# A change to a kernel

A Trainium2 kernel in raw Bass. Each change is traced through the code before it is run; then its result is given, and at the end why.

## The inputs

From the reference program:

~~~python
D_MODEL = 1024
BATCH = 1
SEQ = 512
DEPTH = 1
DEC_BATCH = 8
DEC_SEQ = 1
PAST_LEN = 1024
PAGE_SIZE = 128
MIX_WIDTH = D_MODEL
RWKV_WIDTH = MIX_WIDTH // 2
RWKV_HEAD = 64
RWKV_HEADS = RWKV_WIDTH // RWKV_HEAD
W_LORA = 64
A_LORA = 64
G_LORA = 128
RWKV_COLS = 3 * RWKV_WIDTH + W_LORA + A_LORA + G_LORA
SWA_WIDTH = MIX_WIDTH - RWKV_WIDTH
SWA_HEAD = 64
SWA_HEADS = SWA_WIDTH // SWA_HEAD
SWA_KV_HEADS = 2
KV_WIDTH = SWA_KV_HEADS * SWA_HEAD
SWA_COLS = SWA_WIDTH + 2 * KV_WIDTH
IN_COLS = RWKV_COLS + SWA_COLS
WINDOW = 128
BLOCK = 128
ROPE_THETA = 10000.0
MEM_TOKENS = 256
X_HEADS = 4
X_HEAD = 128
X_WIDTH = X_HEADS * X_HEAD
N_GROUPS = 4
EXPERTS_PER_GROUP = 8
TOP_K = 2
EXPERT_HIDDEN = 128
NORM_EPS = 1e-5
GN_EPS = 64e-5
L2_EPS = 1e-12
kernel_name = 'hymba_rwkv7_swa_sink_hmoe_step'
F32 = jnp.float32
~~~

The reference program's inputs, by name, type and shape:

~~~text
x_prompt: float32 [1, 512, 1024]
x_sample: float32 [8, 1, 1024]
mem_prompt: float32 [1, 256, 1024]
state_rwkv_shift: float32 [1, 8, 1792]
state_rwkv_wkv: float32 [1, 8, 8, 64, 64]
cache_swa_k: float32 [1, 8, 128, 2, 64]
cache_swa_v: float32 [1, 8, 128, 2, 64]
cache_mem_k: float32 [1, 8, 256, 4, 128]
cache_mem_v: float32 [1, 8, 256, 4, 128]
norm_mix: float32 [1, 1024]
w_in: float32 [1, 1024, 2560]
mu_shift: float32 [1, 1792]
w_decay0: float32 [1, 512]
w_decay_up: float32 [1, 64, 512]
a0: float32 [1, 512]
w_a_up: float32 [1, 64, 512]
w_g_up: float32 [1, 128, 512]
k_k: float32 [1, 512]
k_a: float32 [1, 512]
r_k: float32 [1, 8, 64]
ln_x_w: float32 [1, 512]
ln_x_b: float32 [1, 512]
attn_sink: float32 [1, 8]
w_out: float32 [1, 1024, 1024]
norm_cross: float32 [1, 1024]
norm_mem: float32 [1, 1024]
w_cq: float32 [1, 1024, 512]
w_ck: float32 [1, 1024, 512]
w_cv: float32 [1, 1024, 512]
w_co: float32 [1, 512, 1024]
norm_ffn: float32 [1, 1024]
w_group_router: float32 [1, 1024, 4]
b_group_router: float32 [1, 4]
w_expert_router: float32 [1, 1024, 32]
b_expert_router: float32 [1, 32]
w_exp_gate: float32 [1, 4, 8, 1024, 128]
w_exp_up: float32 [1, 4, 8, 1024, 128]
w_exp_down: float32 [1, 4, 8, 128, 1024]
norm_final: float32 [1024]
~~~

## The kernel

This version passes the check below. Parts that the changes do not touch are left out, as marked.

~~~python
from contextlib import ExitStack
import numpy as np
import concourse.bass as bass
from concourse import mybir
F32 = mybir.dt.float32
I32 = mybir.dt.int32
U32 = mybir.dt.uint32
ALU = mybir.AluOpType
ACT = mybir.ActivationFunctionType
X = mybir.AxisListType.X
P = 128
D = 1024
KD = D // P
SEQ = 512
NS = 8
NT = SEQ + NS
HALF = NT // 2
TILES = SEQ // P
# ... lines 19 to 23 left out
RW = 14
# ... lines 25 to 30 left out
L2_EPS = 1e-12
KAPPA = float(np.exp(-0.5))
NEG = -1e30
# ... lines 34 to 44 stand in the diff
FRONT_ORDER = [("proj", 12), ("proj", 13), ("proj", 14), ("lora_in", 0), ("proj", 15), ("mT", 0), ("lora", 0), ("mem", 0),
               ("proj", 4), ("proj", 5), ("proj", 6), ("proj", 7), ("proj", 0), ("pre", 0), ("proj", 1), ("pre", 1),
               ("sums", 0), ("post", 0), ("proj", 2), ("sums", 1), ("pre", 2), ("post", 1), ("proj", 3), ("proj", 8),
               ("sums", 2), ("pre", 3), ("post", 2), ("proj", 9), ("proj", 10), ("sums", 3), ("post", 3),
               ("proj", 11), ("proj", 16), ("proj", 17), ("proj", 18), ("proj", 19)]
RECUR_ORDER = [("tok", 0, 0), ("AB", 0, 0), ("AB", 0, 1), ("N0", 0, 0), ("level", 0, 0), ("level", 0, 1),
               ("sample", 0, 0)] + [("level", 0, k) for k in range(2, 6)] + [("fin", 0, 0)]
for _t in range(1, TILES):
    RECUR_ORDER += [("tok", _t, 0), ("U", _t - 1, 0)] + [("sample", 0, 1)] * (_t == 1) + \
# ... lines 54 to 67 left out
def tile_rows(t):
    return P if t < TILES else NS
def bank_plan():
# ... lines 71 to 87 left out
    for what, t, n in RECUR_ORDER:
# ... lines 89 to 96 left out
        else:
            g += {"tok": [(("tok", t, i), "a") for i in range(3)],
# ... lines 99 to 107 left out
                  "vk": [(("vtok",), "a"), (("kvout",), "a")],
# ... lines 109 to 135 left out
def small_kernel(nc, A, O):
    plan = bank_plan()
    place = {key: n for n, (key, _) in enumerate(plan)}
    rank, count = {}, {"v": 0, "a": 0}
    for key, e in plan:
        count[e] += 1
        rank[key] = (e, count[e])
# ... lines 143 to 149 stand in the diff
                start = at["_end"]
                at["_end"] = start + words
            at[name] = start
            return arena[:, start:start + words]
        at["_end"] = 0
# ... lines 155 to 158 left out
        tri = region("tri", P)
        sel = region("sel", 5 * P).rearrange("p (a t) -> p a t", a=5)
        cosT = region("cosT", NT)
        sinT = region("sinT", NT)
        misc = region("misc", MISC)
# ... lines 164 to 174 left out
        shiftS = region("shiftS", RW * NS).rearrange("p (j n) -> p j n", j=RW)
        PC = region("PC", 32).rearrange("p (c n) -> p c n", c=4)
        wS = region("wS", 32).rearrange("p (c n) -> p c n", c=4)
        hA = region("hA", KD * NT).rearrange("p (k n) -> p k n", k=KD)
        hB = region("hB", KD * NT).rearrange("p (k n) -> p k n", k=KD)
        ring = [region(f"ring{i}", 4096) for i in range(3)]
        PR = region("PR", RW * (NT + 1)).rearrange("p (j n) -> p j n", j=RW)
        SQ = region("SQ", SW * NT).rearrange("p (j n) -> p j n", j=SW)
        B0 = region("B0", 4 * NT).rearrange("p (c n) -> p c n", c=4)
        B1 = region("B1", 4 * NT).rearrange("p (c n) -> p c n", c=4)
        xreg = region("x", 5 * D)
        x = xreg.rearrange("p (t n) -> p t n", t=5)
# ... lines 187 to 193 stand in the diff
        junk = arena[:, at["B0"]:at["B0"] + D]
        prow = arena[:, at["B0"] + 1100:at["B0"] + 1100 + P]
        srow = arena[:, at["B1"]:at["B1"] + RCOLS]
        sg = arena[:, at["x"]:at["x"] + 2080].rearrange("p (c n) -> p c n", c=4)
        aa = arena[:, at["x"] + 2080:at["x"] + 4160].rearrange("p (c n) -> p c n", c=4)
        reset = arena[:, at["x"] + 4160:at["x"] + 4160 + SEQ]
        tmp = [arena[:, at["x"] + 4672 + i * NT:at["x"] + 4672 + (i + 1) * NT] for i in range(9)]
        assert at["x"] + 4672 + 9 * NT <= at["_end"] and at["tokV"] == at["x"] + 5 * D
# ... lines 202 to 204 left out
        Xi = arena[:, at["x"]:at["x"] + 1024].rearrange("p (h t) -> p h t", h=H)
        Mi = [arena[:, at["x"] + 1024 * (1 + i):at["x"] + 1024 * (2 + i)].rearrange("p (h t) -> p h t", h=H)
              for i in range(2)]
        Ni = [arena[:, at["x"] + 1024 * (3 + i):at["x"] + 1024 * (4 + i)].rearrange("p (h t) -> p h t", h=H)
# ... lines 209 to 217 left out
        SS = arena[:, at["hB"] + 2080:at["hB"] + 2080 + 2048].rearrange("p (i j) -> p i j", i=32)
# ... lines 219 to 223 left out
        svt6 = ring[0][0:NS, 0:3072].rearrange("p (a n) -> p a n", a=6)
        ysr = ring[1][0:NS, 512:1024]
        shiftO = arena[0:9, at["tokV"]:at["tokV"] + RCOLS]
        wkvO = ring[1][0:64, 0:512]
        RK = [hA.rearrange("p k n -> p (k n)")[:, i * NT:(i + 1) * NT] for i in range(2)]
        hAf = arena[:, at["hA"]:at["hA"] + KD * NT]
        vtok = hAf[:, 1040:1552].rearrange("p (t n) -> p t n", t=4)
        PTa = hAf[:, 1552:3600].rearrange("p (h a q) -> p h a q", h=H, a=2)
        PTc = arena[:, at["tokV"]:at["tokV"] + 1024].rearrange("p (h a q) -> p h a q", h=XH, a=2)
        kvO = hAf[:, 3600:3984]
        Sm = [ring[2][:, 2048 * i:2048 * (i + 1)] for i in range(2)]
        ropeT = lora[:, 0:HALF]
        SmW = [arena[:, at[f"B{1 - i}"]:at[f"B{1 - i}"] + 2048] for i in range(2)]
        ysq = ring[2][:, 0:4 * NT].rearrange("p (c n) -> p c n", c=4)
        ydev = B0
        Kc = arena[:, at["tokV"]:at["tokV"] + 1024].rearrange("p (b n) -> p b n", b=NS)
        Vc = arena[:, at["tokV"] + 1024:at["tokV"] + 2048].rearrange("p (b n) -> p b n", b=NS)
        kTs = STr[:, 0:1024].rearrange("p (b s) -> p b s", b=NS)
        QD = STr[:, 1024:1088].rearrange("p (b c e) -> p b c e", b=NS, c=4)
        sT = STr[:, 2048:2048 + 64]
        pTs = STr[:, 2112:2112 + 64]
        xn = [arena[:, at["PR"] + i * D:at["PR"] + (i + 1) * D] for i in range(2)]
        kv_ring = [arena[:, at["PR"] + (2 + i) * 1024:at["PR"] + (3 + i) * 1024].rearrange("p (a n) -> p a n", a=2)
# ... lines 247 to 249 left out
            return kv_ring[b] if b < 4 else late[b - 4]
        KT = [arena[:, at["B1"] + i * 1024:at["B1"] + (i + 1) * 1024].rearrange("p (h a s) -> p h a s", h=XH, a=2)
              for i in range(2)]
# ... lines 253 to 261 stand in the diff
        NW = len(wslots)
        we = [arena[:, w:w + 3072].rearrange("p (a n) -> p a n", a=3) for w in wslots]
        xg = [arena[:, at["hA"] + i * D:at["hA"] + (i + 1) * D] for i in range(NB3)]
        yb = [arena[0:BS, at["B0"] + i * D:at["B0"] + (i + 1) * D] for i in range(NB3)]
        xTe = [arena[:, at["PR"] + 6 * D + i * KD * BS:at["PR"] + 6 * D + (i + 1) * KD * BS]
               .rearrange("p (k n) -> p k n", k=KD) for i in range(2)]
        silu, act_f = [arena[:, at["maskAB"] + i * P:at["maskAB"] + (i + 1) * P] for i in range(2)]
        silu, act_e = silu[0:BS], act_f[0:BS]
        actT = arena[:, at["maskAB"] + 2 * P:at["maskAB"] + 2 * P + BS]
        gfin = arena[:, at["tokV"] + 1024:at["tokV"] + 2048]
        wr = STr[:, 256:256 + KD * 36].rearrange("p (k n) -> p k n", k=KD)
        rbias = STr[:, 544:580]
        ydt = [arena[:, at["ring0"] + i * 2048:at["ring0"] + (i + 1) * 2048].rearrange("p (j n) -> p j n", j=2)
               for i in range(5)]
        hBf = arena[:, at["hB"]:at["hB"] + KD * NT]
        off = [0]
        def route_region(n, dt=None):
            v = hBf[:, off[0]:off[0] + n]
            off[0] += n
            return v if dt is None else v.bitcast(dt)
        T5 = TILES + 1
        Lg = route_region(T5 * 36).rearrange("p (t n) -> p t n", t=T5)
        Le = route_region(T5 * NE).rearrange("p (t n) -> p t n", t=T5)
        Ta = route_region(T5 * NE).rearrange("p (t n) -> p t n", t=T5)
        oh = [route_region(T5 * NE).rearrange("p (t n) -> p t n", t=T5) for _ in range(2)]
        ohg = route_region(T5 * 4).rearrange("p (t n) -> p t n", t=T5)
        Mk = route_region(T5 * NE).rearrange("p (t n) -> p t n", t=T5)
        RC = route_region(6 * NE)
# ... lines 290 to 304 stand in the diff
        ids = [route_region(1, I32)[0:BS] for _ in range(NB3)]
        onesm = route_region(P)
        scrap = route_region(5)
        assert off[0] <= KD * NT
# ... lines 309 to 315 stand in the diff
        evac = {"v": sem("emptied_by_vector"), "a": sem("emptied_by_scalar")}
        s_const = sem("constants_loaded")
        s_par = sem("params_loaded")
# ... lines 319 to 353 left out
        s_cache = sem("window_rows_loaded")
        s_newkv = sem("new_window_rows_written")
# ... lines 356 to 363 left out
        s_rope = sem("keys_rotated")
        s_rw = sem("router_weights_loaded")
        s_hn = [sem(f"normed_rows_written{i}") for i in range(2)]
# ... lines 367 to 377 stand in the diff
        s_wd = [sem(f"down_loaded{i}") for i in range(NW)]
        s_osc = sem("beyond_rows_scattered")
        s_free = sem("beyond_block_may_start")
# ... lines 381 to 402 left out
        s_kvw = sem("prompt_window_rows_written")
# ... lines 404 to 415 left out
        def done(eng, key):
            e, k = rank[key]
            eng.wait_ge(evac[e], k)
# ... lines 419 to 425 left out
        block = ctx.enter_context(nc.Block())
        w_in = A["w_in"][0].rearrange("(p k) n -> p k n", k=KD)
        loads = []
        for i, grp in enumerate((3, "w_ck", "w_cv", 1, 0, 2, 4)):
# ... lines 430 to 440 left out
        for key, s, _, _ in loads:
# ... lines 442 to 451 left out
        def _(sp):
# ... lines 453 to 461 left out
            sp.dma_start(srow[0:NS, :], A["state_rwkv_shift"][0]).then_inc(s_par, 16)
            for i, name in enumerate(("norm_mix", "norm_mem", "norm_cross", "norm_ffn")):
# ... lines 464 to 466 left out
            sp.dma_start(x[0:NS, 4, :], A["x_sample"][:, 0, :]).then_inc(s_x[4], 16)
            for i in range(3):
                key, s, src, k = loads[i]
                sp.dma_start(weights(key, k), src).then_inc(s_w[s], 16)
                if i == 0:
                    sp.dma_start(arena[:, P:at["gains"]], c[:, P:at["gains"]]).then_inc(s_const, 16)
                    sp.dma_start(memX, A["mem_prompt"][0].rearrange("(t p) n -> p t n", p=P)).then_inc(s_mem, 16)
                    sp.dma_start(lora[0:64, :], A["w_decay_up"][0]).then_inc(s_const, 16)
                    sp.dma_start(lora[64:128, :], A["w_a_up"][0]).then_inc(s_const, 16)
                    sp.dma_start(gup, A["w_g_up"][0]).then_inc(s_const, 16)
            row = A["attn_sink"]
            sp.dma_start(sinks[:, 0:H], bass.AP(row.tensor, row.offset, [[0, P], [1, H]])).then_inc(s_sink, 16)
            sp.dma_start(sinks[0:64, H:H + 1], bass.AP(row.tensor, row.offset, [[0, NS], [1, H], [1, 1]])) \
# ... lines 480 to 486 left out
            sp.dma_start(O["prompt_mem_k"][0, 0].rearrange("(t p) h d -> p t (h d)", p=P), mkS).then_inc(s_mout, 16)
            done(sp, ("mv", 1))
            sp.dma_start(O["prompt_mem_v"][0, 0].rearrange("(t p) h d -> p t (h d)", p=P), mv).then_inc(s_mout, 16)
            done(sp, ("shift_out", 3))
            sp.dma_start(O["prompt_shift"][0], shiftO[0:1, :]).then_inc(s_shout, 16)
            sp.dma_start(O["sample_shift"][0], shiftO[1:9, :]).then_inc(s_shout, 16)
            for kv in "kv":
                sp.dma_start(O[f"sample_swa_{kv}"][0, :, 0:P - 1], A[f"cache_swa_{kv}"][0, :, 1:P]) \
# ... lines 495 to 502 left out
            for a in range(5):
                src = vec_d[a].rearrange("b (h j) -> (b h) j", j=HD)
                src = bass.AP(src.tensor, src.offset, [[HD, NS * H], [0, 2], [1, HD]])
# ... lines 506 to 508 left out
            sp.dma_start(O["sample_wkv"][0].rearrange("b h (u i) j -> (b h u) (i j)", u=2),
# ... lines 510 to 513 left out
            sp.wait_ge(full, place[("Y", 2)] + 1)
            sp.dma_start(ysr, ys_d).then_inc(s_ysl, 16)
            sp.wait_ge(full, place[("WT", 3)] + 1)
# ... lines 517 to 525 stand in the diff
            done(sp, ("ysT",))
            for i in range(n_early, n_early + 2):
                key, s, src, k = loads[i]
# ... lines 529 to 545 stand in the diff
            sp.wait_ge(s_fin, 1)
            for b in range(4):
                memory_load("k", b, kv_ring[b], s_kvr[b])
# ... lines 549 to 553 left out
            for b in range(4, NS):
                if b == 6:
                    for m in range(4, NS):
# ... lines 557 to 565 left out
            sp.dma_start(rbias[:, 0:4], bass.AP(b1.tensor, b1.offset, [[0, P], [1, 4]])).then_inc(s_rw, 16)
            sp.dma_start(rbias[:, 4:36], bass.AP(b2.tensor, b2.offset, [[0, P], [1, NE]])).then_inc(s_rw, 16)
            sp.dma_start(gfin, bass.AP(b3.tensor, b3.offset, [[0, P], [1, D]])).then_inc(s_rw, 16)
# ... lines 569 to 571 left out
            def load_expert(i, e, gu, dn):
                sp.dma_start(we[i][:, 0, :], wge[bass.ds(e, 1)].rearrange("a p n -> (a p) n")).then_inc(gu, 16)
                sp.dma_start(we[i][:, 1, :], wue[bass.ds(e, 1)].rearrange("a p n -> (a p) n")).then_inc(gu, 16)
                sp.dma_start(we[i][:, 2, :], wde[bass.ds(e, 1)].rearrange("a p n -> (a p) n")).then_inc(dn, 16)
            for t in range(T5):
# ... lines 577 to 584 stand in the diff
            sp.wait_ge(s_hn[0], 48)
            sp.wait_ge(s_hn[1], 32)
# ... lines 587 to 594 stand in the diff
                    sp.wait_ge(s_eid, 1)
                    load_expert(i, it * NW + i, s_wgu[i], s_wd[i])
            for i in range(NB3):
# ... lines 598 to 600 left out
            with sp.If(beyond > 0):
                with sp.Fori(0, OVER) as n:
                    sp.wait_ge(s_free, n + 1)
                    sp.wait_ge(s_eid, 1)
                    e = sp.value_load(eidI[0:1, bass.ds(n, 1)], min_val=0, max_val=NE - 1)
# ... lines 606 to 610 left out
            for t in range(T5):
                R = tile_rows(t)
                sp.dma_start(ydt[t][0:R, :, :], prow_d[t * P:t * P + R]).then_inc(s_yl[t], 16)
            for t in range(T5):
                R = tile_rows(t)
                sp.wait_ge(s_res, t + 1)
                dst = O["y_prompt"][0, t * P:(t + 1) * P, :] if t < TILES else O["y_sample"][:, 0, :]
                sp.dma_start(dst, x[0:R, t, :]).then_inc(s_out, 16)
            sp.wait_ge(s_out, 16 * (2 + T5))
        @block.gpsimd
        def _(pool):
# ... lines 622 to 624 left out
            for n in range(NCH):
                cols = slice(n * CH, (n + 1) * CH)
                inv = small[:, 8:40].rearrange("p (c n) -> p c n", c=4)[:, :, n:n + 1].to_broadcast([P, 4, CH])
# ... lines 628 to 631 left out
            def link(ins):
                chained[0] += 1
                ins.then_inc(s_pch, 1)
                pool.wait_ge(s_pch, chained[0])
            tt = pool.tensor_tensor
            pool.wait_ge(s_svl, 16 * 7)
            a_, b_, k_, w_, r_ = [sv[:, i, :].unsqueeze(1).to_broadcast([P, 32, HD]) for i in range(5)]
            tt(Stmp, SS, a_, ALU.mult).then_inc(s_sa, 1)
            link(tt(SS, SS, w_, ALU.mult))
            pool.wait_ge(s_ssa, 1)
            link(tt(Stmp, b_, ssa.unsqueeze(2).to_broadcast([P, 32, HD]), ALU.mult))
# ... lines 643 to 656 stand in the diff
            def wait(sem, value):
                pool.wait_ge(sem, value)
                pool.wait_ge(s_idx, 1)
# ... lines 660 to 665 left out
            def gather(i, b):
                pool.tensor_copy(idg[i], tokI[0:BS, bass.ds(b, 1)]).then_inc(s_idc, 1)
            def scatter_index(i, b):
                pool.tensor_copy(ids[i], pidI[0:BS, bass.ds(b, 1)]).then_inc(s_idc, 1)
            def start_gather(i, signal=None):
                pool.indirect_dma_start(xg[i][0:BS], None, hn_d, bass.IndirectOffsetOnAxis(idg[i].bitcast(U32), 0),
                                        bounds_check=NT - 1, oob_is_err=False).then_inc(signal or s_gx[i], 16)
            def start_scatter(i):
                pool.indirect_dma_start(pair_d, bass.IndirectOffsetOnAxis(ids[i].bitcast(U32), 0), yb[i], None,
                                        bounds_check=PAIRS_E - 1, oob_is_err=False).then_inc(s_ys[i], 16)
# ... lines 676 to 702 left out
            with pool.If(beyond > 0):
                pool.memset(scrap, 0.0).then_inc(s_free, 1)
                with pool.Fori(0, OVER) as n:
                    wait(s_free, n + 1)
                    pool.tensor_copy(idg[0], tokI[0:BS, bass.ds(n + NE, 1)]).then_inc(s_idc, 1)
                    pool.tensor_copy(ids[0], pidI[0:BS, bass.ds(n + NE, 1)]).then_inc(s_idc, 1)
# ... lines 709 to 712 left out
                    pool.indirect_dma_start(pair_d, bass.IndirectOffsetOnAxis(ids[0].bitcast(U32), 0), yb[0], None,
                                            bounds_check=PAIRS_E - 1, oob_is_err=False).then_inc(s_osc, 16)
# ... lines 715 to 718 left out
        def _(pe):
            last = [None]
            def mm(out, lhsT, rhs, start=True, stop=True):
                last[0] = pe.matmul(out, lhsT, rhs, start=start, stop=stop, skip_group_check=True)
            def tr(out, in_):
                n = in_.shape[0]
                last[0] = pe.transpose(out, in_, ident[0:n, 0:n])
# ... lines 726 to 764 left out
            def lora_products():
                pe.wait_ge(s_const, 64)
# ... lines 767 to 1027 left out
            pe.wait_ge(s_cache, 64)
# ... lines 1029 to 1102 left out
            def prompt_values(t):
# ... lines 1104 to 1113 left out
                for h in range(XH):
                    for a in range(2):
                        mm(o[:, h * P:(h + 1) * P], mv[:, a, h * P:(h + 1) * P], PTc[:, h, a, :], a == 0, a == 1)
                close()
            def keys_T(b):
                pe.wait_ge(s_kvr[b % 4], 16 * (b // 4 + 1))
                for st in range(2):
                    o = reuse(pe, ("ckT", b, st))
                    for h in range(XH):
                        tr(o[:, h * P:(h + 1) * P], kv_ring[b % 4][:, st, h * P:(h + 1) * P])
                    close()
            def sample_scores(b):
                done(pe, ("ckT", b, 1))
                o = reuse(pe, ("cs", b))
                for st in range(2):
                    for h in range(XH):
                        mm(o[:, 4 * st + h:4 * st + h + 1], KT[b % 2][:, h, st, :], qT[:, h, SEQ + b:SEQ + b + 1])
# ... lines 1131 to 1135 left out
            for st in range(2):
                tr(o[0:32, st * P:(st + 1) * P], csS[:, st, :])
# ... lines 1138 to 1140 left out
            for st in range(2):
                tr(o[:, st * 32:(st + 1) * 32], Sm[1][0:32, st * P:(st + 1) * P])
# ... lines 1143 to 1145 left out
            for b in range(NS):
# ... lines 1147 to 1150 left out
                for h in range(XH):
                    for st in range(2):
                        mm(o[:, 4 * b + h:4 * b + h + 1], values_of(b)[:, st, h * P:(h + 1) * P],
# ... lines 1154 to 1158 left out
            for t in range(TILES + 1):
                R = tile_rows(t)
                for n in range(2):
                    o = reuse(pe, ("wc", t, n))
                    for h in range(XH):
                        mm(o[0:R, :], yT[:, h, t * P:t * P + R], weights(("w_co",), 4)[:, h, n * 512:(n + 1) * 512],
# ... lines 1165 to 1169 left out
            for t in range(T5):
                R = tile_rows(t)
                o = reuse(pe, ("route", t))
                for k in range(KD):
                    mm(o[0:R, 0:36], hA[:, k, t * P:t * P + R], wr[:, k, :], k == 0, k == KD - 1)
# ... lines 1175 to 1188 stand in the diff
            bY = [banks[4], banks[5]]
            def rows_T(i, b, r):
                pe.wait_ge(s_gx[i % NB3], r * 32 + (i // NB3 * 16 + 16))
# ... lines 1192 to 1258 left out
        def _(act):
            chain = [0]
            def link(ins):
                chain[0] += 1
                ins.then_inc(a_ch, 1)
                act.wait_ge(a_ch, chain[0])
# ... lines 1265 to 1280 left out
            def projected(key, o):
                _, j, s = key
                dst = PR[:, j, 1 + s * HALF:1 + (s + 1) * HALF] if j < RW else SQ[:, j - RW, s * HALF:(s + 1) * HALF]
                return act.copy(dst, o[:, 0:HALF])
            def lora_sigmoid(key, o):
                name, c, s = key
                dst, bias = (sg, "w_decay0") if name == "lora_w" else (aa, "a0")
# ... lines 1288 to 1294 left out
            for what, n in FRONT_ORDER:
                if what == "proj":
                    from_psum([("proj", n, s) for s in range(2)], projected)
                elif what == "lora_in":
                    act.wait_ge(s_mix, 2)
                    link(act.activation(PR[0:64, 12, 1:1 + NT], PR[0:64, 12, 1:1 + NT], ACT.Tanh))
                    act.activation(PR[:, 13, 1:1 + NT], PR[:, 13, 1:1 + NT], ACT.Sigmoid).then_inc(s_act, 1)
# ... lines 1302 to 1321 left out
            for i in range(6):
                o = filled(act, ("svec", i))
                act.copy(svt6[:, i, :], o[0:NS, :]).then_inc(evac["a"], 1)
# ... lines 1325 to 1339 left out
            for what, t, n in RECUR_ORDER:
                if what == "vk":
                    o = filled(act, ("vtok",))
                    act.copy(vtok, o[:, :].rearrange("p (t n) -> p t n", t=4)).then_inc(evac["a"], 1)
                    o = filled(act, ("kvout",))
                    link(act.copy(kvO[:, 0:P], o[:, 0:P]))
                    act.copy(kvO[0:NS, P:3 * P], o[0:NS, P:3 * P]).then_inc(evac["a"], 1)
# ... lines 1347 to 1428 left out
            act.activation(Ta[:, :, 0:4], Ta[:, :, 0:4], ACT.Exp).then_inc(s_exp2, 1)
# ... lines 1430 to 1465 left out
        def _(dve):
            chain = [0]
            def link(ins):
                chain[0] += 1
                ins.then_inc(v_ch, 1)
                dve.wait_ge(v_ch, chain[0])
            tt, ts, stt = dve.tensor_tensor, dve.tensor_scalar, dve.scalar_tensor_tensor
# ... lines 1473 to 1478 left out
            dve.tensor_copy(shiftS, o[:, 0:RW * NS].rearrange("p (j n) -> p j n", j=RW)).then_inc(evac["v"], 1)
            def first_rows(t):
# ... lines 1481 to 1485 left out
                ts(rows, rows, ms, None, ALU.mult).then_inc(s_xn, 1)
# ... lines 1487 to 1521 left out
            def before_sums(c, mixed):
# ... lines 1523 to 1530 left out
                stt(B1[:, c, :], R_, pcol("r_k", c), K_, ALU.mult, ALU.mult).then_inc(s_rk, 1)
# ... lines 1532 to 1577 left out
            def softmax(n, rows, heads, W, sink):
# ... lines 1579 to 1585 left out
                ts(neg, mx, -1.0, None, ALU.mult).then_inc(s_max, 1)
            def normalise(n, rows, heads, W, sink):
# ... lines 1588 to 1594 left out
                tt(sm, sm, sums.unsqueeze(2).to_broadcast([rows, heads, W]), ALU.mult).then_inc(s_prob, 1)
# ... lines 1596 to 1606 left out
            for what, t, n in RECUR_ORDER:
                hs = slice(n * HALF, (n + 1) * HALF)
                if what == "sample" and n == 0:
                    dve.wait_ge(s_sa, 1)
                    dve.tensor_reduce(ssa, Stmp, X, ALU.add).then_inc(s_ssa, 1)
                elif what == "sample":
                    dve.wait_ge(s_ss, 1)
                    link(tt(Stmp, SS, sv[:, 4, :].unsqueeze(1).to_broadcast([P, 32, HD]), ALU.mult))
                    dve.tensor_reduce(sy, Stmp, X, ALU.add).then_inc(s_ss, 1)
# ... lines 1616 to 1665 left out
                elif what == "fin":
                    for key, dst in (("akv", akv), ("G", Gt)):
                        o = filled(dve, (key, t))
                        dve.tensor_copy(dst, o[:, :]).then_inc(evac["v"], 1)
# ... lines 1670 to 1709 left out
            for g in range(2):
                o = filled(dve, ("ss", g))
                dve.tensor_copy(sT.rearrange("p (b g m) -> p b g m", b=NS, g=2)[:, :, g, :],
                                o[:, 0:32].rearrange("p (b m) -> p b m", b=NS)).then_inc(evac["v"], 1)
            o = filled(dve, ("ssT",))
            ts(SmW[0][0:64, 0:P], o[0:64, 0:P], HD ** -0.5, None, ALU.mult).then_inc(evac["v"], 1)
# ... lines 1716 to 1731 left out
            def residual(key, first, gi, hkey):
# ... lines 1733 to 1740 left out
                for t in range(TILES + 1):
# ... lines 1742 to 1749 left out
                    ts(xn[t % 2][0:R, :], x[0:R, t, :], ms, None, ALU.mult).then_inc(s_xn2, 1)
# ... lines 1751 to 1753 left out
            def gained(hkey, t, gi):
                R = tile_rows(t)
                for i in range(2):
                    o = filled(dve, (hkey, t, i))
                    g = gains[:, gi, 4 * i:4 * i + 4].unsqueeze(2).to_broadcast([P, 4, R])
                    tt(hA[:, 4 * i:4 * i + 4, t * P:t * P + R],
                       o[:, :].rearrange("p (k n) -> p k n", k=4)[:, :, 0:R], g, ALU.mult).then_inc(evac["v"], 1)
            dve.wait_ge(s_kvw, 32)
            residual("wo", 0, 2, "xT2")
            for what, n in CROSS_ORDER:
                if what == "xs":
                    sm = Sm[(5 + n) % 2][:, 0:1024].rearrange("p (h s) -> p h s", h=XH)
                    for i in range(2):
                        o = filled(dve, ("xs", n, i))
                        ts(sm[:, 2 * i:2 * i + 2, :], o[:, :].rearrange("p (n s) -> p n s", n=2), P ** -0.5, None,
# ... lines 1769 to 1780 left out
            ts(Sm[1][0:32, 0:MT], o[0:32, 0:MT], P ** -0.5, None, ALU.mult).then_inc(evac["v"], 1)
# ... lines 1782 to 1786 left out
            o = filled(dve, ("co",))
            dve.tensor_copy(yT[:, 0:4, SEQ:NT], o[:, 0:4 * NS].rearrange("p (b h) -> p h b", h=XH)) \
                .then_inc(evac["v"], 1)
# ... lines 1790 to 1798 stand in the diff
                tt(Lg[0:R, t, :], o[0:R, 0:36], rbias[0:R, :], ALU.add).then_inc(evac["v"], 1)
            done(dve, ("route", 4))
            def wide(a, n):
                return a.unsqueeze(2).to_broadcast([P, T5, n])
            def first_max(src, n, top, out):
                io = iota[:, 0:n].unsqueeze(1).to_broadcast([P, T5, n])
                link(dve.tensor_reduce(top, src, X, ALU.max))
                link(tt(out, src, wide(top, n), ALU.is_lt))
                link(stt(out, out, 100.0, io, ALU.mult, ALU.add))
                link(dve.tensor_reduce(mi, out, X, ALU.min))
                link(tt(out, io, wide(mi, n), ALU.is_equal))
            lg, le = Lg[:, :, 0:4], Lg[:, :, 4:36]
            first_max(lg, 4, gmx, ohg)
            tt(Ta[:, :, 0:4], lg, wide(gmx, 4), ALU.subtract).then_inc(s_exp1, 1)
            dve.wait_ge(s_exp2, 1)
            link(dve.tensor_reduce(psel, Ta[:, :, 0:4], X, ALU.add))
            link(dve.reciprocal(psel, psel))
            link(ts(ohg, ohg, -NEG, NEG, ALU.mult, ALU.add))
            for t in range(T5):
                tt(Le[:, t, :].rearrange("p (g e) -> p g e", g=4), le[:, t, :].rearrange("p (g e) -> p g e", g=4),
                   ohg[:, t, :].unsqueeze(2).to_broadcast([P, 4, 8]), ALU.add)
            link(dve.memset(small[:, 44:45], 0.0))
            first_max(Le, NE, m1, oh[0])
            link(stt(Le, oh[0], NEG, Le, ALU.mult, ALU.add))
            first_max(Le, NE, m2, oh[1])
            tt(ee, m2, m1, ALU.subtract).then_inc(s_exp1, 1)
            for j in range(2):
                link(tt(oh[j], oh[j], wide(valid, NE), ALU.mult))
            tt(Mk, oh[0], oh[1], ALU.add).then_inc(s_mk, 1)
            dve.wait_ge(s_exp2, 2)
            link(ts(m1, ee, 1.0, None, ALU.add))
# ... lines 1830 to 1835 left out
            cnt_e = RC[:, T5 * NE:]
            link(ts(nb, cnt_e, float(BS - 1), None, ALU.add))
            link(dve.tensor_copy(nbI, nb))
            link(ts(nbI, nbI, BSHIFT, None, ALU.arith_shift_right))
            link(dve.tensor_copy(nb, nbI))
            link(ts(nb, nb, -1.0, 0.0, ALU.add, ALU.max))
            link(dve.tensor_tensor_scan(cum, zer, nb, 0.0, ALU.mult, ALU.add))
            link(tt(nb, cum, nb, ALU.subtract))
            link(stt(nb, nb, float(NE - 1), iota[:, 0:NE], ALU.add, ALU.subtract))
            rk = RC[:, 0:T5 * NE].rearrange("p (t e) -> p t e", t=T5)
            link(ts(far, rk, float(BS), None, ALU.is_ge))
            link(tt(far, far, nb.unsqueeze(1).to_broadcast([P, T5, NE]), ALU.mult))
            link(tt(far, far, iota[:, 0:NE].unsqueeze(1).to_broadcast([P, T5, NE]), ALU.add))
# ... lines 1849 to 1859 stand in the diff
            link(ts(eid[:, 0:OVER], eid[:, 0:OVER], float(NE - 1), None, ALU.min))
# ... lines 1861 to 1868 stand in the diff
                g = gains[:, 3, :].unsqueeze(2).to_broadcast([P, KD, BS])
                return tt(xTe[i % 2], bX[:, 0:KD * BS].rearrange("p (k n) -> p k n", k=KD), g, ALU.mult)
            def rows_out(i, b):
# ... lines 1872 to 1904 left out
            def combined(t):
                R = tile_rows(t)
                dve.wait_ge(s_yl[t], 16)
                link(stt(x[0:R, t, :], ydt[t][0:R, 0, :], cw[0][0:R, t:t + 1], x[0:R, t, :], ALU.mult, ALU.add))
                stt(x[0:R, t, :], ydt[t][0:R, 1, :], cw[1][0:R, t:t + 1], x[0:R, t, :], ALU.mult, ALU.add) \
                    .then_inc(s_comb, 1)
            def final_rows(t):
# ... lines 1912 to 1915 left out
                stt(x[0:R, t, :], x[0:R, t, :], ms, gfin[0:R, :], ALU.mult, ALU.mult).then_inc(s_res, 1)
            combined(0)
            for t in range(1, T5):
                combined(t)
                final_rows(t - 1)
            final_rows(T5 - 1)
# ... lines 1922 to 1926 left out
_OUTS = [('y_prompt', (1, 512, 1024)), ('y_sample', (8, 1, 1024)), ('prompt_shift', (1, 1, 1792)),
         ('prompt_wkv', (1, 1, 8, 64, 64)), ('prompt_swa_k', (1, 1, 128, 2, 64)),
         ('prompt_swa_v', (1, 1, 128, 2, 64)), ('prompt_mem_k', (1, 1, 256, 4, 128)),
         ('prompt_mem_v', (1, 1, 256, 4, 128)), ('sample_shift', (1, 8, 1792)), ('sample_wkv', (1, 8, 8, 64, 64)),
         ('sample_swa_k', (1, 8, 128, 2, 64)), ('sample_swa_v', (1, 8, 128, 2, 64))]
def tables():
    i = np.arange(P)
    ident = np.eye(P, dtype=np.float32)
    bones = (i[:, None] // HD == i[None, :] // HD).astype(np.float32)
    strict = bones * (i[:, None] < i[None, :])
    incl = bones * (i[:, None] <= i[None, :])
    diff = i[:, None] + P - np.arange(2 * P)[None, :]
    band = np.where((diff >= 0) & (diff < P), 0.0, NEG)
    tri = (i[:, None] < i[None, :]).astype(np.float32)
    swap = ((i[:, None] ^ 32) == i[None, :]).astype(np.float32)
    dup = [((i[:, None] // HD == g) & (i[:, None] % HD == i[None, :] % HD)).astype(np.float32) for g in range(2)]
    dsw = [((i[:, None] // HD == g) & ((i[:, None] % HD) ^ 32 == i[None, :] % HD)).astype(np.float32)
           for g in range(2)]
    pos = np.concatenate([np.arange(SEQ), np.full(NS, 1024)]).astype(np.float32)
    inv = (np.float32(10000.0) ** (-np.arange(32, dtype=np.float32) * np.float32(2.0) / np.float32(64)))
    ang = (pos[None, :] * inv.astype(np.float32)[:, None]).astype(np.float32)
# ... lines 1948 to 1957 stand in the diff
    import concourse.bacc as _bacc
    from concourse.bass_utils import run_bass_kernel_spmd as _run
    nc = _bacc.Bacc("TRN2", target_bir_lowering=False, num_devices=1)
    arrays, A, O = {}, {}, {}
    for name in _INS:
        a = np.ascontiguousarray(inputs[name])
        arrays[f"in_{name}"] = a
        A[name] = nc.dram_tensor(f"in_{name}", a.shape, mybir.dt.from_np(a.dtype), kind="ExternalInput").ap()
    c = tables()
    arrays["in_tables"] = c
    A["c_tables"] = nc.dram_tensor("in_tables", c.shape, F32, kind="ExternalInput").ap()
    for name, shape in _OUTS:
        O[name] = nc.dram_tensor(f"out_{name}", shape, F32, kind="ExternalOutput").ap()
    small_kernel(nc, A, O)
    r = _run(nc, [arrays], core_ids=[0])
    return tuple(r.results[0][f"out_{name}"] for name, _ in _OUTS)
~~~

## The check

Each version is built for the chip and then run in the instruction-level simulator with its race detector on. The run must end, and the outputs must be finite and agree with the reference within bounds. A version can fail by a data race, a semaphore race, a deadlock, NaN or inf, wrong values, a read of memory that it has not written, or a refusal by the build. The simulator fills memory that was never written with NaN and refuses most reads of bytes that still belong to an earlier tile.

## Change 1, to the kernel above

~~~diff
--- before.py
+++ after.py
@@ -34,11 +34,12 @@
 NE = 32
 FH = 128
 PAIRS_E = 2 * NT
-BS = 64
+BS = 32
 BSHIFT = BS.bit_length() - 1
 OVER = (PAIRS_E - 1) // BS
 NBLK = NE + OVER
-MISC = NBLK + 16
+COUNT = max(NBLK, BS)
+MISC = COUNT + 16
 BANKS = 8
 PAR_ROWS = (("mu_shift", 14), ("w_decay0", 4), ("a0", 4), ("k_k", 4), ("k_a", 4), ("r_k", 4), ("ln_x_w", 4),
             ("ln_x_b", 4))
@@ -143,7 +144,7 @@
     with ExitStack() as ctx:
         def sem(name):
             return ctx.enter_context(nc.semaphore(name))
-        arena = ctx.enter_context(nc.sbuf_tensor("arena", [P, 53150], F32))
+        arena = ctx.enter_context(nc.sbuf_tensor("arena", [P, 53166], F32))
         at = {}
         def region(name, words, start=None):
             if start is None:
@@ -187,7 +188,7 @@
         tokV = region("tokV", TILES * 512).rearrange("p (t n) -> p t n", t=TILES)
         STr = region("ST", 9 * 256)
         ST = STr.rearrange("p (s c i) -> p s c i", s=9, c=4)
-        assert at["_end"] <= 53150, at["_end"]
+        assert at["_end"] <= 53166, at["_end"]
         memT = arena[:, at["hB"]:at["hB"] + KD * MT].rearrange("p (k n) -> p k n", k=KD)
         memX = arena[:, at["hB"] + 2080:at["hB"] + 2080 + 2048].rearrange("p (t n) -> p t n", t=2)
         mkS = arena[:, at["hB"] + 2080:at["hB"] + 2080 + 1024].rearrange("p (t n) -> p t n", t=2)
@@ -253,9 +254,9 @@
         csS = STr[:, 0:64].rearrange("p (a n) -> p a n", a=2)
         cpS = STr[:, 64:128].rearrange("p (a n) -> p a n", a=2)
         qT = SQ[:, 0:4, :]
-        iota = misc[:, 0:NBLK]
-        pair_no = misc[:, NBLK:NBLK + 10].rearrange("p (t j) -> p t j", j=2)
-        valid = misc[:, NBLK + 10:NBLK + 15]
+        iota = misc[:, 0:COUNT]
+        pair_no1 = misc[:, COUNT:COUNT + 10]
+        valid = misc[:, COUNT + 10:COUNT + 15]
         NB3 = 4
         wslots = [at["ring0"] + i * 3072 for i in range(4)] + [at["SQ"], at["lora"], at["PR"], at["PR"] + 3072]
         assert at["stat"] - at["lora"] == 3072
@@ -290,15 +291,20 @@
         slot_all = route_region(T5 * NE).rearrange("p (t n) -> p t n", t=T5)
         gmx, psel, m1, m2, mi, ee = [route_region(T5) for _ in range(6)]
         cw = [route_region(T5) for _ in range(2)]
-        sl = [route_region(T5) for _ in range(2)]
-        slI = [route_region(T5, I32) for _ in range(2)]
+        J = 2 * T5
+        slot = route_region(J)
+        slot_block = route_region(J)
+        slot_blockI = route_region(J, I32)
+        in_block = route_region(J * NBLK).rearrange("p (j b) -> p j b", j=J)
+        in_row = route_region(J * BS).rearrange("p (j r) -> p j r", j=J)
         nb, cum, zer = [route_region(NE) for _ in range(3)]
         big = route_region(OVER * NE).rearrange("p (b e) -> p b e", b=OVER)
         far = route_region(T5 * NE).rearrange("p (t n) -> p t n", t=T5)
         eid = route_region(OVER + 1)
         eidI = route_region(OVER + 1, I32)
         nbI = route_region(NE, I32)
-        slot_rows = route_region(BS)
+        pid = route_region(NBLK)
+        none = route_region(NBLK)
         pidI = route_region(NBLK, I32)
         tokI = route_region(NBLK, I32)
         idg = [route_region(1, I32)[0:BS] for _ in range(NB3)]
@@ -309,7 +315,6 @@
         banks = [ctx.enter_context(nc.psum_tensor(f"bank{i}", [P, 512], F32)) for i in range(BANKS)]
         vec_d = nc.dram_tensor("vec_d", (6, NS, 512), F32, kind="Internal").ap()
         hn_d = nc.dram_tensor("hn_d", (NT, D), F32, kind="Internal").ap()
-        slot_d = nc.dram_tensor("slot_d", (NBLK * BS, 1), F32, kind="Internal").ap()
         pair_d = nc.dram_tensor("pair_d", (PAIRS_E, D), F32, kind="Internal").ap()
         ys_d = nc.dram_tensor("ys_d", (NS, 512), F32, kind="Internal").ap()
         full = sem("psum_full")
@@ -367,11 +372,7 @@
         s_mk = sem("choices_ready")
         s_exp1 = sem("router_exponents_ready")
         s_exp2 = sem("router_exponentials_done")
-        s_init = sem("slot_table_cleared")
-        s_sinit = sem("slot_table_written")
         s_slot = sem("slots_ready")
-        s_scat = sem("slots_scattered")
-        s_srow = sem("slot_rows_loaded")
         s_eid = sem("expert_ids_ready")
         s_idx = sem("row_indices_ready")
         s_wgu = [sem(f"gate_up_loaded{i}") for i in range(NW)]
@@ -517,9 +518,20 @@
             for t in range(TILES):
                 sp.dma_start(x[:, t, :], A["x_prompt"][0, t * P:(t + 1) * P, :]).then_inc(s_xr[t], 16)
             sp.dma_start(x[0:NS, 4, :], A["x_sample"][:, 0, :]).then_inc(s_xr[4], 16)
+            done(sp, ("kvout",))
+            sp.dma_start(O["prompt_swa_k"][0, 0].rearrange("p h d -> p (h d)"), kvO[:, 0:P]).then_inc(s_kvw, 16)
+            sp.dma_start(O["prompt_swa_v"][0, 0].rearrange("p h d -> p (h d)"), vtok[:, 3, :]).then_inc(s_kvw, 16)
+            for i, kv in enumerate("kv"):
+                sp.dma_start(O[f"sample_swa_{kv}"][0, :, P - 1].rearrange("b h d -> b (h d)"),
+                             kvO[0:NS, (1 + i) * P:(2 + i) * P]).then_inc(s_newkv, 16)
+            sp.wait_ge(s_newkv, 32)
             done(sp, ("wkvT",))
             for kv, dst in (("k", Kc), ("v", Vc)):
                 sp.dma_start(dst[0:P - 1, :, :], A[f"cache_swa_{kv}"][0, :, 1:P].rearrange("b p h d -> p b (h d)")) \
+                    .then_inc(s_cache, 16)
+            for kv, dst in (("k", Kc), ("v", Vc)):
+                sp.dma_start(dst[P - 1:P, :, :],
+                             O[f"sample_swa_{kv}"][0:1, :, P - 1].rearrange("a b h d -> a b (h d)")) \
                     .then_inc(s_cache, 16)
             sp.dma_start(O["prompt_wkv"][0, 0].rearrange("h i j -> i h j"),
                          wkvO.rearrange("i (h j) -> i h j", h=H)).then_inc(s_wkvo, 16)
@@ -529,17 +541,6 @@
                 if i == n_early + 1:
                     sp.wait_ge(s_wkvo, 16)
                 sp.dma_start(weights(key, k), src).then_inc(s_w[s], 16)
-            done(sp, ("kvout",))
-            sp.dma_start(O["prompt_swa_k"][0, 0].rearrange("p h d -> p (h d)"), kvO[:, 0:P]).then_inc(s_kvw, 16)
-            sp.dma_start(O["prompt_swa_v"][0, 0].rearrange("p h d -> p (h d)"), vtok[:, 3, :]).then_inc(s_kvw, 16)
-            for i, kv in enumerate("kv"):
-                sp.dma_start(O[f"sample_swa_{kv}"][0, :, P - 1].rearrange("b h d -> b (h d)"),
-                             kvO[0:NS, (1 + i) * P:(2 + i) * P]).then_inc(s_newkv, 16)
-            sp.wait_ge(s_newkv, 32)
-            for kv, dst in (("k", Kc), ("v", Vc)):
-                sp.dma_start(dst[P - 1:P, :, :],
-                             O[f"sample_swa_{kv}"][0:1, :, P - 1].rearrange("a b h d -> a b (h d)")) \
-                    .then_inc(s_cache, 16)
             def memory_load(kv, b, dst, signal):
                 src = A[f"cache_mem_{kv}"][0, b]
                 sp.dma_start(dst, src.rearrange("(a p) h d -> p a (h d)", p=P)).then_inc(signal, 16)
@@ -577,8 +578,6 @@
                 R = tile_rows(t)
                 sp.wait_ge(s_xn2, 6 + t)
                 sp.dma_start(hn_d[t * P:t * P + R, :], xn[t % 2][0:R, :]).then_inc(s_hn[t % 2], 16)
-            sp.wait_ge(s_init, 1)
-            sp.dma_start(slot_d.rearrange("(b p) a -> b (p a)", p=BS), slot_rows[0:NBLK, :]).then_inc(s_sinit, 16)
             sp.wait_ge(full, place[("wc", 4, 1)] + 1)
             for i in range(6):
                 load_expert(i, i, s_wgu[i], s_wd[i])
@@ -587,8 +586,6 @@
             sp.wait_ge(full, place[("xT3", 4, 1)] + 1)
             for i in range(6, 8):
                 load_expert(i, i, s_wgu[i], s_wd[i])
-            sp.wait_ge(s_scat, 16 * 2 * T5)
-            sp.dma_start(slot_rows[0:NBLK, :], slot_d.rearrange("(b p) a -> b (p a)", p=BS)).then_inc(s_srow, 16)
             with sp.Fori(1, NE // NW) as it:
                 for i in range(NW):
                     sp.wait_ge(s_pY, it * NW + (i + 1 - NW))
@@ -643,14 +640,6 @@
             link(tt(SS, SS, Stmp, ALU.add))
             link(tt(Stmp, k_, svv.unsqueeze(2).to_broadcast([P, 32, HD]), ALU.mult))
             tt(SS, SS, Stmp, ALU.add).then_inc(s_ss, 1)
-            pool.wait_ge(s_sinit, 16)
-            pool.wait_ge(s_slot, 1)
-            pool.wait_ge(s_const, 64)
-            for t in range(T5):
-                for j in range(2):
-                    pool.indirect_dma_start(slot_d, bass.IndirectOffsetOnAxis(slI[j][:, t:t + 1].bitcast(U32), 0),
-                                            pair_no[:, t, j:j + 1], None, bounds_check=NBLK * BS - 1,
-                                            oob_is_err=False).then_inc(s_scat, 16)
             pool.wait_ge(s_idx, 1)
             for i in range(2):
                 pool.wait_ge(s_hn[i], 16 * (3 - i))
@@ -1175,14 +1164,16 @@
                 close()
             pe.wait_ge(s_mk, 1)
             o = reuse(pe, ("ranks",))
-            for t in range(T5 + 1):
-                lhs = [(onesm, u) for u in range(min(t, T5))] + ([(tri, t)] if t < T5 else [])
-                for n, (m, u) in enumerate(lhs):
-                    mm(o[:, t * NE:(t + 1) * NE], m, Mk[:, u, :], n == 0, n == len(lhs) - 1)
+            for t in range(T5):
+                later = T5 - t
+                mm(o[:, (t + 1) * NE:(T5 + 1) * NE].rearrange("p (u e) -> p u e", u=later), onesm,
+                   Mk[:, t, :].unsqueeze(1).to_broadcast([P, later, NE]), t == 0, t == T5 - 1)
+                mm(o[:, t * NE:(t + 1) * NE], tri, Mk[:, t, :], t == 0, True)
             close()
-            pe.wait_ge(s_srow, 16)
+            pe.wait_ge(s_slot, 1)
             o = reuse(pe, ("slots",))
-            tr(o[0:BS, 0:NBLK], slot_rows[0:NBLK, :])
+            for j in range(J):
+                mm(o[0:BS, 0:NBLK], in_row[:, j, :], in_block[:, j, :], j == 0, j == J - 1)
             close()
             done(pe, ("slots",))
             bX, bG, bA = banks[0], [banks[2], banks[6]], banks[3]
@@ -1790,9 +1781,7 @@
             residual("wc", 5, 3, "xT3")
             link(dve.memset(Lg, 0.0))
             dve.memset(onesm, 1.0)
-            dve.memset(zer, 1.0)
-            dve.memset(slot_rows, 1e6).then_inc(s_init, 1)
-            dve.wait_ge(s_init, 1)
+            link(dve.memset(zer, 1.0))
             for t in range(T5):
                 R = tile_rows(t)
                 o = filled(dve, ("route", t))
@@ -1849,11 +1838,19 @@
             link(stt(slot_all, far, float(BS), rk, ALU.mult, ALU.add))
             link(ts(mi, valid, -1e6, 1e6, ALU.mult, ALU.add))
             for j in range(2):
+                sj = slot[:, j * T5:(j + 1) * T5]
                 link(tt(Ta, oh[j], slot_all, ALU.mult))
-                link(dve.tensor_reduce(sl[j], Ta, X, ALU.add))
-                link(tt(sl[j], sl[j], mi, ALU.add))
-            link(dve.tensor_copy(slI[0], sl[0]))
-            dve.tensor_copy(slI[1], sl[1]).then_inc(s_slot, 1)
+                link(dve.tensor_reduce(sj, Ta, X, ALU.add))
+                link(tt(sj, sj, mi, ALU.add))
+            link(dve.tensor_copy(slot_blockI, slot))
+            link(ts(slot_blockI, slot_blockI, BSHIFT, None, ALU.arith_shift_right))
+            link(dve.tensor_copy(slot_block, slot_blockI))
+            link(stt(slot, slot_block, float(-BS), slot, ALU.mult, ALU.add))
+            tt(in_block, iota[:, 0:NBLK].unsqueeze(1).to_broadcast([P, J, NBLK]),
+               slot_block.unsqueeze(2).to_broadcast([P, J, NBLK]), ALU.is_equal)
+            link(tt(in_row, iota[:, 0:BS].unsqueeze(1).to_broadcast([P, J, BS]),
+                    slot.unsqueeze(2).to_broadcast([P, J, BS]), ALU.is_equal))
+            tt(in_row, in_row, pair_no1.unsqueeze(2).to_broadcast([P, J, BS]), ALU.mult).then_inc(s_slot, 1)
             link(tt(big, cum.unsqueeze(1).to_broadcast([P, OVER, NE]),
                     iota[:, 0:OVER].unsqueeze(2).to_broadcast([P, OVER, NE]), ALU.is_le))
             link(dve.tensor_reduce(eid[:, 0:OVER], big, X, ALU.add))
@@ -1861,8 +1858,10 @@
             link(dve.tensor_copy(eid[:, OVER:OVER + 1], cum[:, NE - 1:NE]))
             dve.tensor_copy(eidI, eid).then_inc(s_eid, 1)
             o = filled(dve, ("slots",))
-            dve.tensor_copy(pidI[0:BS], o[0:BS, 0:NBLK]).then_inc(evac["v"], 1)
+            link(ts(none[0:BS], o[0:BS, 0:NBLK], 0.5, 1e6, ALU.is_lt, ALU.mult))
+            stt(pid[0:BS], o[0:BS, 0:NBLK], -1.0, none[0:BS], ALU.add, ALU.add).then_inc(evac["v"], 1)
             done(dve, ("slots",))
+            link(dve.tensor_copy(pidI[0:BS], pid[0:BS]))
             ts(tokI[0:BS], pidI[0:BS], 1, None, ALU.arith_shift_right).then_inc(s_idx, 1)
             bX, bG, bY = banks[0], [banks[2], banks[6]], banks[4]
             def rows_gained(i):
@@ -1948,10 +1947,10 @@
     cos = np.tile(np.cos(ang), (4, 1))
     sin = np.tile(np.concatenate([-np.sin(ang), np.sin(ang)]), (2, 1))
     misc = np.zeros((P, MISC), np.float32)
-    misc[:, 0:NBLK] = np.arange(NBLK)
+    misc[:, 0:COUNT] = np.arange(COUNT)
     tok = np.arange(TILES + 1)[None, :] * P + i[:, None]
-    misc[:, NBLK:NBLK + 10] = (2 * tok[:, :, None] + np.arange(2)).reshape(P, 10)
-    misc[:, NBLK + 10:NBLK + 15] = tok < NT
+    misc[:, COUNT:COUNT + 10] = (2 * tok[:, None, :] + np.arange(2)[:, None] + 1).reshape(P, 10)
+    misc[:, COUNT + 10:COUNT + 15] = tok < NT
     parts = [ident, bones, strict, incl, strict, incl, band, tri, swap, dup[0], dup[1], dsw[0], dsw[1], cos, sin, misc]
     return np.concatenate(parts, axis=1).astype(np.float32)
 def kernel(**inputs):
~~~

### Trace

1. Hunks in the diff's order.
- Constants: `BS` 64→32, so `BSHIFT` 5, `OVER` 1039//32 = 32, `NBLK` 64, `COUNT` 64, `MISC` 80.
- Arena 53150→53166 words.
- `misc` views: `iota`, `pair_no1`, `valid`.
- Route regions in hB: `sl`, `slI`, `slot_rows` go; `slot`, `slot_block`, `slot_blockI`, `in_block`, `in_row`, `pid`, `none` come.
- `slot_d` and five semaphores go.
- SP: the `kvout` stores and cache row P-1 loads move ahead; the `slot_d` clear and reload go.
- Pool: the slot scatters go.
- PE: `ranks` matmuls reordered, `slots` built by ten matmuls.
- DVE: memsets, slot arithmetic, `pid`, `none`.
- Host table: `misc` columns.

2. Space. `MISC` grows from 48+16 = 64 to 80 words, which is the 16 words added to the arena. Route words: Lg 180, Le 160, Ta 160, oh 320, ohg 20, Mk 160, RC 192, slot_all 160 make 1352. Six T5 give 1382, cw 1392, the three J vectors 1422. `in_block` 640 gives 2062, `in_row` 320 gives 2382, nb/cum/zer 2478, big 1024 gives 3502, far 3662, eid and eidI 3728, nbI 3760, pid and none 3888, pidI and tokI 4016, idg and ids 4024, onesm 4152, scrap 4157. `assert off[0] <= KD * NT` allows 4160. It holds with three words left.

3. Do the longer route regions hit live data in hB? SS and memX lie at hB+2080 on, but belong to earlier phases. The `late` buffers are defined in omitted lines. The first printed writes, `memset(Lg)` and `memset(onesm)`, follow `residual("wc", ...)`, which consumes PE results issued after the value matmuls. MATMULs complete in program order by the Trainium skill's TensorE page, so earlier PE readers are finished. No fault is shown.

4. Block shapes at 32 rows. `xTe` occupies PR+6144 to PR+6656, inside 14*521 = 7294. `xg` keeps its four D-word buffers in hA. `rows_T` waits `r * 32 + (i // NB3 * 16 + 16)`: the 32 is two uses times 16, not BS. This closes.

5. SP move. Does waiting for `("kvout",)` earlier make a cycle? The position of "vk" in `RECUR_ORDER` is omitted. The wait follows `full >= place[("WT", 3)] + 1`, and no printed line makes kvout depend on a later SP load. The new rows are stored, `s_newkv` reaches 32, then they are read back. The Kc and Vc row P-1 loads now follow `done(sp, ("wkvT",))`, the same guard as rows 0..126. `s_cache` still reaches 64 from four DMAs. No fault is shown.

6. Removed waits. SP no longer waits `s_init` or `s_scat`; PE's `s_srow` wait became `s_slot`. `s_slot` has one increment, on the last `in_row` multiply, and PE is its only printed waiter. Pool waits `s_idx`, still incremented by the `tokI` instruction. Counts agree.

7. Host table. `2 * tok[:, None, :] + arange(2)[:, None] + 1` has shape (P,2,5), so column j*5+t holds 2*tok+j+1. `sj = slot[:, j * T5:(j + 1) * T5]` has the same order. This closes.

8. DVE slots. An invalid row gets 1e6: 1e6>>5 is 31250 and the remainder 0, so `in_block` is all zero there. `in_block` has no own increment; the following linked `in_row` compare completes behind it on the FIFO DVE queue, and the multiply reads linked data. For an empty slot, `none` is 1e6 and `pid` 999999, out of bounds and skipped since `oob_is_err=False`. The `stt` has one PSUM input. The `slots` evacuation has one increment. These are legal.

9. PE `slots`. Ten matmuls write the same `o[0:32, 0:64]`; only j == 0 starts. Each accumulates on bits set by the first. With unique slots the sum is pair+1, exact. This closes if slots are unique, which rests on `ranks`.

10. PE `ranks`. Each column block v should hold the ones products of tiles u<v plus the tri product of tile v. Trip t=0: `later` is 5; the ones matmul writes columns 32..191 with start True. Then `mm(o[:, 0:32], tri, Mk[:, 0, :], t == 0, True)` starts again in the same bank. Does the second start touch columns 32..191? The Trainium skill (PSUM page) says a first matmul clears the written bits of the whole 2 KiB bank on the quadrants it writes, leaving data, and that a later non-start matmul overwrites where the bit is clear. Both outputs cover all 128 partitions, so the bits of columns 32..191 are cleared.

11. Trip t=1: the ones matmul writes columns 64..191 with start False; the bits are clear, so Mk[0]'s counts are overwritten. The tri matmul writes columns 32..63, clear too, and overwrites Mk[0]'s prefix. Trip t=2: ones into 96..191 adds to Mk[1]'s counts, tri into 64..95 adds. Trip t=4: ones into 160..191 adds, tri into 128..159 adds. All blocks 1..5 lack Mk[0]. The removed code ran each column group to its end before the next start, so its bit clears cost nothing. `skip_group_check=True` is on every such matmul, so a refusal by the group check is not indicated.

12. Consequence. Tile 1's ranks restart at 0, as tile 0's do. The two tiles make 512 choices over 32 experts, so some expert is chosen in both, giving two pairs one slot. Example: pairs 4 and 260 in one slot give (5+261)-1 = 265; neither 4 nor 260 is taken from this slot. Each valid pair has just this one slot, so colliding pairs lose their own entry. An index above 1039 is skipped silently. Another sum may coincide with a lost pair, but with many collisions that will not restore all of them.

13. What do the lost rows hold? `pair_d` is Internal DRAM, written in the printed lines only by scatters at `ids`. `ydt[t]` loads all rows through `prow_d`, and `combined` multiplies and adds them into `x`. Omitted lines might clear `pair_d`, but none shown does. Memory never written is NaN in the simulator, so the `ydt` loads would read NaN. If the rows were cleared or refilled by stray sums, the result would still be wrong but finite.

14. Ranking. The second start in the `ranks` bank is certain on every schedule, since PE order is fixed. Its first visible effect should be NaN from unwritten `pair_d` rows; finite wrong values come next, and a report of the unwritten read itself third. The other changes traced show no fault. The forecast is a failure by NaN.

Verdict before the run: it produces NaN or inf (chance of passing: 4 in 100).

### Result

The version failed with a data race.

~~~text
RaceCondition: Single-core race (core 0)
WRITE(pair_d) without proper synchronization with prior op WRITE(pair_d) that updates rows_scattered0 to 16, but this WRITE only waited on rows_scattered0 >= 0. Both are SDMA packets (numbered per (queue, engine) ring, over the whole run, in the order their producers registered them): prior is packet #5 on SWDGE queue 0 (qPoolDynamic) engine 2; current is packet #7 on SWDGE queue 0 (qPoolDynamic) engine 4: different SDMA engines of one queue, and nothing but a waited semaphore orders packets across engines. Remedy: wait the earlier DMA's semaphore before issuing the later one, or keep every pa [cut]
Prior Instruction I-495 :  PL DMACopy out=[dt.float32@pair_d_set:[[1024, 1040], [1, 1024]]] in=[dt.float32@arena_set+37532:[[53166, 32], [1, 1024]], dt.uint32@arena_set+14690:[[53166, 32], [1, 1]], R[Pool_val_1039_493]] queue=qPoolDynamic mode=Copy oob_is_err=False cce_op=AluOpType.bypass single_packet=False ant_dge_precooked=False  update:S[rows_scattered0]+=16
Current Instruction I-531 :  PL DMACopy out=[dt.float32@pair_d_set:[[1024, 1040], [1, 1024]]] in=[dt.float32@arena_set+38556:[[53166, 32], [1, 1024]], dt.uint32@arena_set+14691:[[53166, 32], [1, 1]], R[Pool_val_1039_529]] queue=qPoolDynamic mode=Copy oob_is_err=False cce_op=AluOpType.bypass single_packet=False ant_dge_precooked=False  update:S[rows_scattered1]+=16
~~~

## Trying a fix

Steps 10 to 12 found it: the `tri` matmul's second start in `ranks` gives pairs shared slots. Their summed numbers can name another pair's `pair_d` row, so scatter I-531 rewrites a row of I-495, having waited on `rows_scattered0 >= 0`, not 16. The message's remedy is cut.

~~~diff
--- before.py
+++ after.py
@@ -1169,5 +1169,5 @@
                 mm(o[:, (t + 1) * NE:(T5 + 1) * NE].rearrange("p (u e) -> p u e", u=later), onesm,
                    Mk[:, t, :].unsqueeze(1).to_broadcast([P, later, NE]), t == 0, t == T5 - 1)
-                mm(o[:, t * NE:(t + 1) * NE], tri, Mk[:, t, :], t == 0, True)
+                mm(o[:, t * NE:(t + 1) * NE], tri, Mk[:, t, :], False, True)
             close()
             pe.wait_ge(s_slot, 1)
~~~

Only the first `onesm` matmul now clears the bank's bits. Columns 0 to 31 stay clear, so the first `tri` product overwrites there; all later products add. Slots become unique and the scatters name disjoint rows. No count or space total moves. The remaining risk is the `beyond > 0` path, which 32-row blocks use more and which is partly left out; its waits may hide a second race. Chance of passing: 80 in 100.

The patched version passed the check.

The run confirms that the single start flag was the whole fault of this version under the check; the patched version was not run on a chip. The patch cures the fault: the slots become distinct again, and the scatters stay as free of each other as before. It gives up no overlap and no part of the change. The worry about a second race on the `beyond > 0` path rested on partly left-out lines, and none was reported.

## Why change 1 failed

The deciding rule is on the Trainium skill's PSUM page: a start clears the written bits of the whole 2 KiB bank on the quadrants it writes, not the data. Before the change, each column group was finished before the next one started, and distinct slots kept the rows of separate scatters disjoint. A chip would be harmed: the clearing is measured on trn2 and raises no error.

The trace in hindsight. Steps 10 and 11 reached the cause. The forecast failed in steps 12 to 14. Step 12 said "Another sum may coincide with a lost pair" and asked only whether that restores rows. It did not ask whether a sum equals a pair still held by another block, although its own 265 is below `bounds_check=PAIRS_E - 1` = 1039.

`start_scatter` puts each buffer's scatter on its own `s_ys[i]`. Their only printed protection is that no row is named twice, which the fault destroys. Step 13 then went straight to the `ydt` loads, which come after the scatters. Step 14 ranked NaN first and left the race out altogether.

Step 12 also claimed too much: 512 choices over 32 experts do not force an expert into both tiles. Two disjoint sets of experts would fit the count, so the overlap depends on the inputs. Step 1 miscounted: the diff removes four semaphores (`s_init`, `s_sinit`, `s_scat`, `s_srow`), not five, which does not bear on the fault.

To carry over. When accumulation groups over disjoint columns of one bank are interleaved on the same quadrants, allow a start only on the first matmul issued there. Groups that each finish before the next one starts may each have their own start, as in the removed code. If the results become scatter indices, check whether wrong ones can repeat a row between scatters that only disjoint rows keep apart.
